# A change to a kernel

A Trainium2 kernel in raw Bass. Each change is traced through the code before it is run; then its result is given, and at the end why.

## The inputs

From the reference program:

~~~python
D_MODEL = 1024
BATCH = 1
SEQ = 256
DEPTH = 1
M_HEADS = 4
M_HEAD_DIM = D_MODEL // (2 * M_HEADS)
M_CHUNK = 64
CONV_W = 4
A_HEADS = 8
A_KV_GROUPS = 2
A_HPG = A_HEADS // A_KV_GROUPS
A_HEAD_DIM = D_MODEL // (2 * A_HEADS)
CMP_BLOCK = 32
CMP_STRIDE = 16
SEL_BLOCK = 64
SEL_TOP_N = 16
WINDOW = 512
Q_BLOCK = 128
FORCED_BONUS = 1e3
NUM_BUCKETS = 32
MAX_DISTANCE = 128
N_EXPERTS = 32
TOP_K = 4
D_EXPERT = D_MODEL
SWIGLU_LIMIT = 7.0
SWIGLU_ALPHA = 1.702
EXPERT_ROWS = 128
EPS = 1e-6
D_MIX = M_HEADS * M_HEAD_DIM + A_HEADS * A_HEAD_DIM
SPLIT_SIZES = (
    M_HEADS * M_HEAD_DIM,
    M_HEADS * M_HEAD_DIM,
    M_HEADS * M_HEAD_DIM,
    M_HEADS * M_HEAD_DIM,
    M_HEADS,
    M_HEADS,
    A_HEADS * A_HEAD_DIM,
    A_KV_GROUPS * A_HEAD_DIM,
    A_KV_GROUPS * A_HEAD_DIM,
    A_KV_GROUPS * A_HEAD_DIM,
    A_KV_GROUPS * A_HEAD_DIM,
    A_KV_GROUPS * A_HEAD_DIM,
    A_KV_GROUPS * A_HEAD_DIM,
    A_HEADS * 3,
)
D_IN = sum(SPLIT_SIZES)
DEPTH_2 = 2
def setup_inputs(seed=0):
    out = dict(first_inputs(seed))
    for name, value in second_inputs(seed + 1).items():
        if name != "x":
            out[name + "_2"] = value
    return out
def setup_inputs(seed=0):
    import zlib
    import numpy as np
    out = dict(_drawn_inputs(seed))
    spreads = {}
    factors = {'g_post_ffn': 3.16,
     'pos_cmp_k': 8.0,
     'b_router': 3.717,
     'b_up': 8.0,
     'b_down': 8.0,
     'q_norm_g_2': 8.0,
     'k_norm_g_2': 7.055,
     'lambda_q1_2': 3.279,
     'subln_g_2': 4.251,
     'b_rg_2': 8.0,
     'b_ig_2': 8.0,
     'rec_norm_g_2': 3.858,
     'norm_ffn_g_2': 3.72}
    for name, (base, spread) in spreads.items():
        noise = np.random.default_rng([zlib.crc32(name.encode()), seed]).standard_normal(out[name].shape)
        drawn = base * np.exp(spread * noise) if base else spread * noise
        out[name] = __import__('jax').numpy.asarray(drawn.astype(out[name].dtype))
    for name, factor in factors.items():
        out[name] = (out[name] * factor).astype(out[name].dtype)
    return out
~~~

## The kernel

This version passes the check below. Parts that the changes do not touch are left out, as marked.

~~~python
import math
from contextlib import ExitStack
import numpy as np
import concourse.bass as bass
from concourse import mybir
F32 = mybir.dt.float32
I32 = mybir.dt.int32
ALU = mybir.AluOpType
ACT = mybir.ActivationFunctionType
AX_X = mybir.AxisListType.X
P = 128
D = 1024
CHUNKS = D // P
S = 256
# ... lines 15 to 41 left out
SLOTS, SLOT = 13, 2048
EARLY_SLOTS = 8
# ... lines 44 to 56 left out
    half = BUCKETS // 2
# ... lines 58 to 61 left out
def constants():
# ... lines 63 to 82 left out
    cos, sin = np.ones((P, 3, HD2), np.float32), np.zeros((P, 3, ROPE), np.float32)
# ... lines 84 to 99 left out
ROWS1 = dict(b_ada=48, g_pre_mix=8, g_post_mix=8, g_pre_ffn=8, g_post_ffn=8, conv_qk=32)
# ... lines 101 to 118 left out
        self.eng.wait_ge(self.sem, self.base + self.n)
def early_order():
    order, ada = [("ada", j) for j in range(8)], 8
    for j in range(13):
        order.append(("w_in", j))
        if j in PAIR_AFTER:
            order += [("ada", ada), ("ada", ada + 1)]
            ada += 2
    return order + [("ada", j) for j in range(ada, 24)] + [("w_out", j) for j in range(4)]
PAIR_AFTER = (1, 3, 5, 7, 8, 10, 12)
EARLY = early_order()
EARLY_AT = {k: n for n, k in enumerate(EARLY)}
N_EARLY = len(EARLY)
W_IN_COLS = [0, 256, 512, 768, C_KC, C_QA, C_QA + 256, C_KS, C_KW, 1024, 1280, 1536, 1792]
def filled_before(slot):
    return sum(1 for n in range(N_EARLY) if n % EARLY_SLOTS == slot)
# ... lines 135 to 141 stand in the diff
cmp_scored cmp_logit cmp_exp cmp_prob cmp_turned cmp_pt scored max_ready prob_ready prob_scaled
p_turned pt_ready pv_made ya_ready y_made y_out sq_y_ready y_summed x1_ready
var_ready y_var n2_var n2_sq n2_summed h2_turned h2_rows routed logits_ready logit_exp_in logit_exp gates_ready
placed listed list_turned table_ready biases_in gates_turned gates_t steps_v steps_a ada_used cmp_w_in rows_copied c_in c_turned params2_in params2_turned lam_in lam_exp lam_made lru_log""".split()
PASS_SEMS = """sel_ready hot_ready pg_ready bias_used u_free sig_ready act_ready gathered x_rows
scattered x_copied x_turned pg_turned pg_rows act_turned act_t y_rows acc_done steps""".split()
AGAIN = {
    "m_sq": ("params_turned", 1), "m_summed": ("params_ready", 1), "m_root": ("x_turned", 1), "m_y": ("trel_made", 1),
    "m_x": ("residual_ready", 1), "n_sq": ("trel_copied", 1), "n_summed": ("cmp_bias_made", 1),
    "n_root": ("cmp_bias_ready", 1), "n_h": ("bias_turned", 1), "xr_made": ("z_made", 15), "xr_out": ("z_out", 15),
    "gt_made": ("bias_ready", 1), "gt_out": ("sq_ready", 1), "rows_made": ("norm_summed", 1), "rows_sq": ("var_ready", 1),
    "rows_summed": ("rstd_ready", 1), "rows_root": ("c_sig", 1), "rows_free": ("c_silu", 1), "roped": ("ada_made", 1),
    "rows_turned": ("ada_rest_made", 1), "qk_in": ("mod_ready", 1), "xc_ready": ("h_ready", 8),
    "gates_made": ("h2_ready", 8), "gates_sig": ("scored", 8), "lru_exp": ("max_ready", 8), "mult_in": ("prob_ready", 8),
    "mult_out": ("prob_scaled", 8), "gelu_in": ("p_turned", 8), "gelu_sig": ("pt_ready", 8), "rec_sq": ("pv_made", 8),
    "rec_mean": ("conv_ready", 4), "rec_root": ("conv_sig", 4), "rec_ready": ("qk_ready", 4), "v_made": ("kcv_ready", 1),
# ... lines 158 to 167 left out
def build(nc, x, c, w_ada, b_ada, g_pre_mix, g_post_mix, g_pre_ffn, g_post_ffn, w_in, b_gates, conv_qk,
# ... lines 169 to 174 left out
    r1, n1 = rows_at(ROWS1, 0)
    r2, n2 = rows_at(ROWS2, n1)
    pos_at = n1 + n2
    n_cols = pos_at + 64
    trel = nc.dram_tensor("bias_by_distance", (AH, 384), F32)
    with ExitStack() as ctx:
        def sb(name, shape, dt=F32, stack=ctx):
            return stack.enter_context(nc.sbuf_tensor(name, shape, dt))
        s = {n: ctx.enter_context(nc.semaphore(n)) for n in SEMS}
        slot_in = [ctx.enter_context(nc.semaphore(f"slot_in{i}")) for i in range(SLOTS)]
        pb = [ctx.enter_context(nc.psum_tensor(f"bank{i}", [P, 512], F32)) for i in range(8)]
        ring = sb("ring", [P, SLOTS, SLOT])
        cst = sb("cst", [P, cwidth])
        C = {n: cst[:, a:a + w] for n, (a, w) in cat.items()}
        PC = sb("param_cols", [P, n_cols])
        xT = sb("xT", [P, CHUNKS, T2])
        ones = sb("ones", [P, P])
# ... lines 192 to 197 left out
        mod = sb("modulation", [P, 48])
        gt1 = sb("gt1", [P, CHUNKS])
        gt2 = sb("gt2", [P, CHUNKS])
        A2 = sb("A2", [P, CHUNKS])
# ... lines 202 to 213 left out
        PR1 = b1("param_rows1", [n1, P])
        PR2 = b1("param_rows2", [n2, P])
# ... lines 216 to 221 left out
        spare = ring[:, EARLY_SLOTS:SLOTS, :].rearrange("p a n -> p (a n)")
        spare_at = [0]
        def in_spare(n):
            a = spare_at[0]
            spare_at[0] += n
            assert spare_at[0] <= (SLOTS - EARLY_SLOTS) * SLOT
# ... lines 228 to 235 left out
        in_spare((SLOTS - EARLY_SLOTS - 1) * SLOT - spare_at[0])
        MR = in_spare(2 * 512).rearrange("p (a n) -> p a n", a=2)
# ... lines 238 to 240 left out
        sc = b1("silu_c", [P, CHUNKS])
        share = b1("share", [P, 1])
# ... lines 243 to 302 left out
        def slab_src(kind, j):
            if kind == "ada":
# ... lines 305 to 311 left out
        MOD_AT = 400
        def mod_bank(p):
            return 6 + p % 2 if p < 4 else 7
        def slab(slot, k, n):
            return ring[:, slot, 0:k * n].rearrange("p (k n) -> p k n", k=k)
        def early_used(n):
            kind, j = EARLY[n]
            return (s["ada_used"], j + 1) if kind == "ada" else (s["z_made"], j + 3) if kind == "w_in" else (s["y_made"], j + 1)
        N_PARAM, N_PARAM2, N_SMALL = 6 + 4, 9, 3 + 2 + 4
        def sync_block1(sp):
# ... lines 322 to 326 left out
            rows = dict(b_ada=b_ada[0].rearrange("(r p) -> r p", p=P), g_pre_mix=g_pre_mix[0].rearrange("(r p) -> r p", p=P),
                        g_post_mix=g_post_mix[0].rearrange("(r p) -> r p", p=P), g_pre_ffn=g_pre_ffn[0].rearrange("(r p) -> r p", p=P),
                        g_post_ffn=g_post_ffn[0].rearrange("(r p) -> r p", p=P),
# ... lines 330 to 337 left out
            for n, (kind, j) in enumerate(EARLY):
                if n == 1:
                    sp.dma_start(cst[:, at_ident + P:cwidth], consts[:, at_ident + P:cwidth]).then_inc(s["consts_in"], 16)
                if n >= EARLY_SLOTS:
                    sp.wait_ge(*early_used(n - EARLY_SLOTS))
                sp.dma_start(slab(n % EARLY_SLOTS, CHUNKS, 256), slab_src(kind, j)).then_inc(slot_in[n % EARLY_SLOTS], 16)
        def scalar_loads(act):
# ... lines 345 to 352 left out
            for name, src in rows.items():
                a = r2[name] - n1
# ... lines 355 to 359 left out
        def gpsimd_block1(pool):
            pool.memset(rbx[BUCKETS:BUCKETS + 1, :], NEG).then_inc(s["const_ready"], 1)
            pool.wait_ge(s["const_ready"], 1)
            pool.memset(ones[:], 1.0).then_inc(s["const_ready"], 1)
# ... lines 364 to 366 left out
            pool.memset(share[:], 1.0 / 32).then_inc(s["const_ready"], 1)
# ... lines 368 to 373 left out
        def scalar_block1(act):
# ... lines 375 to 379 left out
            act.activation(sc[:], pb[4][:, 448:448 + CHUNKS], ACT.Sigmoid).then_inc(s["c_sig"], 1)
# ... lines 381 to 388 left out
            root("norm_summed", pb[5], "var_ready")
# ... lines 390 to 454 left out
            act.activation(GW[:, 2, :], GW[:, 1, :], ACT.Ln, bias=ones[0:MH, 0:1]).then_inc(s["gate_log"], 1)
# ... lines 456 to 496 left out
                act.wait_ge(s["y_made"], j + 1)
                act.activation(hv[:, 2 * j:2 * j + 2, :], pb[j][:].rearrange("p (k n) -> p k n", k=2), ACT.Copy).then_inc(s["y_out"], 1)
            root("y_summed", pb[4], "y_var")
            root("n2_summed", pb[5], "n2_var")
            for b in range(4):
                act.wait_ge(s["h2_turned"], b + 1)
                act.activation(h2[:, b // 2, 512 * (b % 2):512 * (b % 2) + 512], pb[b][:], ACT.Copy).then_inc(s["h2_rows"], 1)
            act.wait_ge(s["logit_exp_in"], 1)
            act.activation(RW[:, 4, :, :], RW[:, 3, :, :], ACT.Exp).then_inc(s["logit_exp"], 1)
            act.wait_ge(s["lam_in"], 1)
            act.activation(lam_sum[:, 1:2], lam_sum[:, 0:1], ACT.Exp).then_inc(s["lam_exp"], 1)
            st(act.activation(lru_c[:, 1, :], lru_c[:, 0, :], ACT.Exp))
            act.activation(lru_c[:, 2, :], lru_c[:, 1, :], ACT.Ln, bias=ones[:, 0:1]).then_inc(s["lru_log"], 1)
            act.wait_ge(s["gates_turned"], 1)
            act.activation(gtT[:], pb[5][0:E, 0:S], ACT.Copy).then_inc(s["gates_t"], 1)
        def vector_block1(dve):
            st = Steps(dve, s["steps_v"])
# ... lines 514 to 521 stand in the diff
            tt(sqv, xv, xv, ALU.mult).then_inc(s["sq_ready"], 1)
            dve.wait_ge(s["var_ready"], 1)
            dve.reciprocal(rstd[:, 0:S], rstd[:, 0:S]).then_inc(s["rstd_ready"], 1)
            modulation_rows(0)
            dve.wait_ge(s["params_turned"], 1)
            dve.tensor_copy(PC[:, 0:n1], pb[4][:, 0:n1])
            dve.tensor_copy(PC[:, pos_at:n_cols], pb[4][:, n1:n1 + 64]).then_inc(s["params_ready"], 1)
            modulation_rows(1)
            dve.wait_ge(s["rstd_ready"], 1)
            st(tt(sqv, xv, spread(rstd[:, 0:S], CHUNKS), ALU.mult))
            dve.wait_ge(s["cmp_bias_made"], 1)
            dve.tensor_copy(CB[:], pb[0][:, 0:240]).then_inc(s["cmp_bias_ready"], 1)
            modulation_rows(2)
            modulation_rows(3)
            dve.wait_ge(s["params_ready"], 1)
            dve.wait_ge(s["trel_out"], 16)
            dve.wait_ge(s["ada_made"], 1)
            st(tt(mod[:, 0:16], pb[4][:, MOD_AT:MOD_AT + 16], PC[:, 0:16], ALU.add))
            st(stt(A1[:], mod[:, 8:16], 1.0, pc("g_pre_mix", CHUNKS), ALU.add, ALU.mult))
            for k in range(CHUNKS):
                ts(hv[:, k, :], sqv[:, k, :], A1[:, k:k + 1], mod[:, k:k + 1], ALU.mult, ALU.add).then_inc(s["h_ready"], 1)
            def conv(j):
                dve.wait_ge(s["z_out"], 3 + j)
                cw = lambda w, ch: PC[:, r1["conv_qk"] + 8 * w + ch:r1["conv_qk"] + 8 * w + ch + 1]
                for w in (3, 2, 1, 0):
                    for ch in (2 * j, 2 * j + 1):
                        src = ZC[:, ch, w:w + S]
                        if w == 3:
                            ins = ts(CV[:, ch, :], src, cw(w, ch), None, ALU.mult)
                        else:
                            ins = stt(CV[:, ch, :], src, cw(w, ch), CV[:, ch, :], ALU.mult, ALU.add)
# ... lines 553 to 561 left out
            modulation_rows(4)
            conv(2)
            conv(3)
            modulation_rows(5)
            dve.wait_ge(s["z_out"], 7)
            for kv in range(2):
                for half in range(2):
                    for g in range(AG):
                        rows_g = slice(AD * g, AD * g + AD)
                        for odd in range(2):
                            a = pos_at + CMP_BLOCK * kv + CMP_STRIDE * half + odd
                            data = KCV[rows_g, kv, :].rearrange("p (j m odd) -> p j m odd", m=PAIRS_L, odd=2)[:, :, :, odd]
                            ins = tt(KP[AD * odd:AD * odd + AD, kv, half, g, :, :], data,
                                     spread(PC[rows_g, a:a + CMP_STRIDE - 1:2], S // CMP_STRIDE), ALU.add)
            ins.then_inc(s["kcv_ready"], 1)
            silu(0)
            modulation_rows(6)
            silu(1)
            modulation_rows(7)
            silu(2)
            modulation_rows(8)
            f, ig = GR[:, 1, :], GR[:, 0, :]
            st(stt(GW[:, 0, :], f, -1.0, f, ALU.mult, ALU.min))
# ... lines 585 to 592 stand in the diff
            st(dve.tensor_tensor_scan(GW[:, 4, :], row1, GW[:, 3, :], 0.0, ALU.mult, ALU.add))
            st(tt(GW[:, 5, :], ig, GW[:, 4, :], ALU.subtract))
            st(dve.tensor_tensor_scan(MM[:, 0, :], row1, GW[:, 5, :], -3.0e38, ALU.mult, ALU.max))
            tt(MM[:, 1, :], MM[:, 0, :], GW[:, 4, :], ALU.add).then_inc(s["rows_ready"], 1)
# ... lines 597 to 609 stand in the diff
                    dve.wait_ge(s["w_ready"], h - 1)
                ts(DE[:, h % 2, 0:S], pb[h][:, 0:S], aC[:, h:h + 1], 0.0, ALU.subtract, ALU.max)
                ts(DE[:, h % 2, S:384], pb[h][:, P:S], aC[:, MH + h:MH + h + 1], 0.0, ALU.subtract, ALU.max)\
                    .then_inc(s["decay_in"], 1)
            def weights(h):
                dve.wait_ge(s["qk_made"], h + 1)
                dve.wait_ge(s["decay_masked"], h + 1)
                if h >= 2:
                    dve.wait_ge(s["num_made"], h - 1)
                stt(WT[:, h % 2, :], pb[4 + h % 2][:, 0:384], MD ** -0.5, DE[:, h % 2, :], ALU.mult, ALU.mult)\
                    .then_inc(s["w_ready"], 1)
            def head_out(h):
                dve.wait_ge(s["num_made"], h + 1)
                dve.wait_ge(s["floor_ready"], h + 1)
                bank = pb[6 + h % 2]
                dd = DD[:, h % 2, :]
                st(stt(dd, bank[:, S:2 * S], -1.0, EN[:, h % 2, :], ALU.mult, ALU.max))
                st(tt(dd, bank[:, S:2 * S], dd, ALU.max))
                st(dve.reciprocal(dd, dd))
                st(tt(dd, dd, SO[:, h, :], ALU.mult))
                tt(yv[:, h, :], bank[:, 0:S], dd, ALU.mult).then_inc(s["ym_ready"], 1)
            decay(0)
            decay(1)
            weights(0)
            for h in range(MH):
                if h + 1 < MH:
                    weights(h + 1)
# ... lines 637 to 642 stand in the diff
                         CB[:, 120 * par:120 * par + 120].rearrange("p (a i) -> p a i", i=NCMP), ALU.add)
            st(ins)
            st(dve.tensor_reduce(CM[:, 0, :], CL[:], AX_X, ALU.max))
            st(ts(CM[:, 0, :], CM[:, 0, :], -1.0e29, None, ALU.max))
            tt(CL[:], CL[:], spread_last(CM[:, 0, :], NCMP), ALU.subtract).then_inc(s["cmp_logit"], 1)
            dve.wait_ge(s["cmp_exp"], 1)
            st(dve.tensor_reduce(CM[:, 1, :], CL[:], AX_X, ALU.add))
            st(ts(CM[:, 1, :], CM[:, 1, :], 1.0e-30, None, ALU.max))
            st(dve.reciprocal(CM[:, 2, :], CM[:, 1, :]))
            for par in range(2):
                gate = GA[:].rearrange("p q (hh par b) -> p par q hh b", par=2, b=3)[:, par, :, :, 0]
                ins = tt(CM[:, 3, 8 * par:8 * par + 8].rearrange("p (q hh) -> p q hh", q=2),
                         CM[:, 2, 8 * par:8 * par + 8].rearrange("p (q hh) -> p q hh", q=2), gate, ALU.mult)
            st(ins)
            tt(CL[:], CL[:], spread_last(CM[:, 3, :], NCMP), ALU.mult).then_inc(s["cmp_prob"], 1)
            def pair_logits(p):
# ... lines 659 to 666 left out
            def pair_scale(p):
                br = p % 2
                a, b = 2 * p, 2 * p + 2
                dve.wait_ge(s["prob_ready"], p + 1)
                st(dve.reciprocal(SM[:, a:b, :], SM[:, a:b, :]))
                for side, h in enumerate(heads_of(p)):
                    g = 3 * h + 1 + br
                    ins = tt(SM[:, 2 * p + side, :], SM[:, 2 * p + side, :], GA[:, :, g], ALU.mult)
                st(ins)
                for side in range(2):
                    u, rows = 2 * p + side, prob_rows(p, side)
                    ts(rows[:, 0:P], rows[:, 0:P], SM[:, u, 0:1], None, ALU.mult)
                    ins = ts(rows[:, P:384], rows[:, P:384], SM[:, u, 1:2], None, ALU.mult)
                ins.then_inc(s["prob_scaled"], 1)
            pair_logits(0)
            pair_logits(1)
            for p in range(PAIRS):
# ... lines 684 to 689 stand in the diff
                tt(sqv[:, 2 * j:2 * j + 2, :], part, part, ALU.mult).then_inc(s["sq_y_ready"], 1)
            def square(k):
                dve.wait_ge(s["x1_ready"], k + 1)
                tt(sqv[:, k, :], xv[:, k, :], xv[:, k, :], ALU.mult).then_inc(s["n2_sq"], 1)
            dve.wait_ge(s["y_var"], 1)
            st(dve.reciprocal(rstd[:, 0:S], rstd[:, 0:S]))
            st(tt(sqv, hv, spread(rstd[:, 0:S], CHUNKS), ALU.mult))
            for k in range(CHUNKS):
                stt(xv[:, k, :], sqv[:, k, :], gt1[:, k:k + 1], xv[:, k, :], ALU.mult, ALU.add).then_inc(s["x1_ready"], 1)
                if k >= 1:
                    square(k - 1)
            square(CHUNKS - 1)
            dve.wait_ge(s["n2_var"], 1)
            st(dve.reciprocal(rstd[:, 0:S], rstd[:, 0:S]))
            st(tt(sqv, xv, spread(rstd[:, 0:S], CHUNKS), ALU.mult))
            for k in range(CHUNKS):
                ts(hv[:, k, :], sqv[:, k, :], A2[:, k:k + 1], mod[:, 24 + k:25 + k], ALU.mult, ALU.add).then_inc(s["h2_ready"], 1)
# ... lines 707 to 716 left out
            for t in range(TT):
                ins = dve.tensor_tensor_scan(RW[:, 2, t, :], ones[:, 0:E], RW[:, 1, t, :], 0.0, ALU.mult, ALU.add)
            st(ins)
            st(ts(RS[:, 0, :], RS[:, 0, :], -1.0, float(TOPK), ALU.mult, ALU.add))
# ... lines 721 to 724 left out
            dve.sem_inc(s["logits_ready"], 1)
# ... lines 726 to 734 left out
            lru = PC[:, r2["lru_L_2"]:r2["lru_L_2"] + 8]
            st(tt(LQ[:], LQ[:], LK[:], ALU.mult))
            dve.tensor_reduce(lam_sum[:, 0:1], LQ[:], AX_X, ALU.add)
            stt(lru_c[:, 0, :], lru, -1.0, lru, ALU.mult, ALU.min).then_inc(s["lam_in"], 1)
            for l in range(L2):
                a = r2["subln_g_2"] + l
                ts(gains[:, l:l + 1], PC[:, a:a + 1], 1.0 - LAM_INIT[l], None, ALU.mult)
            dve.wait_ge(s["placed"], 1)
            places = pb[7][:, 0:2 * E].rearrange("p (t e) -> p t e", t=TT)
            st(stt(pmx[:, :, 0:E], places, 1.0, picked, ALU.add, ALU.mult))
            st(ts(pmx[:, :, 0:E], pmx[:, :, 0:E], -1.0, None, ALU.add))
            for b in range(1, BLOCKS):
                ins = ts(pmx[:, :, E * b:E * b + E], pmx[:, :, 0:E], -float(CAP * b), None, ALU.add)
            dve.wait_ge(s["lru_log"], 1)
            st(stt(lru_c[:, 0, :], lru, 0.0, lru_c[:, 2, :], ALU.min, ALU.subtract))
            ts(lru_c[:, 1, :], lru_c[:, 0, :], LRU_C, None, ALU.mult)
            ts(lru_c[:, 2, :], lru_c[:, 0, :], -LRU_C, None, ALU.mult)
            dve.wait_ge(s["lam_made"], 1)
            for l in range(L2):
                ts(lam[:, l:l + 1], pb[4][:, l:l + 1], -1.0, -LAM_INIT[l], ALU.mult, ALU.add)
# ... lines 755 to 757 left out
            for b in range(1, BLOCKS):
                ins = ts(by_expert[:, :, b], over[:, 5, 0:E], float(CAP * b), None, ALU.is_gt)
            st(ins)
            st(dve.tensor_tensor_scan(over[:, 1, :], ones[:, 0:OVER], over[:, 0, :], 0.0, ALU.mult, ALU.add))
            st(stt(over[:, 2, :], over[:, 1, :], C["number"][:, 0:1], over[:, 0, :], ALU.is_equal, ALU.mult))
            st(tt(over[:, 3, :], over[:, 2, :], C["column"][:, 0:OVER], ALU.mult))
            dve.tensor_reduce(pickc[:], over[:, 3, :], AX_X, ALU.add).then_inc(s["listed"], 1)
            dve.wait_ge(s["list_turned"], 1)
            items = lists[0:1, 0, :]
            st(dve.tensor_copy(items, pb[6][0:1, 256:256 + ITEMS + 1]))
            st(ts(lists[0:1, 1, :], items, float(E), -float(E), ALU.is_ge, ALU.mult))
            for b in range(2, BLOCKS):
                st(ts(lists[0:1, 2, :], items, float(E * b), -float(E), ALU.is_ge, ALU.mult))
                st(tt(lists[0:1, 1, :], lists[0:1, 1, :], lists[0:1, 2, :], ALU.add))
            st(tt(lists[0:1, 3, :], items, lists[0:1, 1, :], ALU.add))
            dve.sem_inc(expert_used, EXPERT_SLABS)
            done_by = over[0:1, 1, :].rearrange("p (e b) -> p e b", b=BLOCKS)[:, :, BLOCKS - 1]
            dve.tensor_copy(table[0:1, 0, :], items)
            dve.tensor_copy(table[0:1, 1, :], lists[0:1, 3, :])
            dve.tensor_copy(table[0:1, 2, 0:E], done_by).then_inc(s["table_ready"], 1)
        def tensor_block1(pe):
            mm, tp = pe.matmul, pe.transpose
            ident = C["ident"]
            def arrive(n):
# ... lines 782 to 790 stand in the diff
                    w = arrive(EARLY_AT["ada", j])
                    for k in range(CHUNKS):
                        g = 32 * (k % 4)
                        ins = mm(bank[g:g + 32, 256 * (j % 2):256 * (j % 2) + 256], sc[:, k:k + 1].broadcast_to([P, 32]), w[:, k, :],
# ... lines 795 to 804 stand in the diff
            pe.wait_ge(s["x_in"], 32)
            for t in range(TT):
                for k in range(CHUNKS):
                    tp(pb[2 * t + k // 4][:, P * (k % 4):P * (k % 4) + P], xin[:, t, P * k:P * k + P], ident)
            for k in range(CHUNKS):
                ins = tp(pb[5][:, META * k:META * k + META], metain[:, P * k:P * k + P], ident[0:META, 0:META])
            ins.then_inc(s["x_turned"], 1)
            pe.wait_ge(s["const_ready"], 6)
            pe.wait_ge(s["sq_ready"], 1)
            for k in range(CHUNKS):
                ins = mm(pb[5][:, 0:S], mean_d[:], sqv[:, k, :], start=(k == 0), stop=(k == CHUNKS - 1))
            ins.then_inc(s["norm_summed"], 1)
            pe.wait_ge(s["c_silu"], 1)
            modulation(0)
            pe.wait_ge(s["params_in"], 16 * N_PARAM)
            tp(pb[4][:, 0:n1], PR1[:], ident[0:n1, 0:n1])
            tp(pb[4][:, n1:n1 + 64], POSR[:], ident[0:64, 0:64]).then_inc(s["params_turned"], 1)
# ... lines 822 to 826 left out
            modulation(1)
# ... lines 828 to 835 left out
            modulation_columns(0)
            modulation(2)
            modulation_columns(1)
            modulation(3)
            modulation_columns(2)
            modulation_columns(3).then_inc(s["ada_made"], 1)
# ... lines 842 to 850 left out
            def columns(dst, w, first=False):
                for k in range(CHUNKS):
                    if first:
                        pe.wait_ge(s["h_ready"], k + 1)
# ... lines 855 to 858 left out
                    ins = mm(dst, hv[:, k, P * t:P * t + P], w(k), start=(k == 0), stop=(k == CHUNKS - 1))
                return ins
            pe.wait_ge(s["bias_ready"], 1)
            pe.wait_ge(s["small_in"], 16 * N_SMALL)
            columns(unit(0)[0:MH, 0:S], lambda k: wg[:, k, 0:4], first=True)
            columns(pb[0][0:MH, S:2 * S], lambda k: wg[:, k, 4:8]).then_inc(s["z_made"], 1)
            for t in range(TT):
                ins = rows(unit(1)[:, 24 * t:24 * t + 24], lambda k: wga[:, k, :], t)
            ins.then_inc(s["z_made"], 1)
            def column_unit(u, j):
                w = arrive(EARLY_AT["w_in", j])
                bank = unit(u)
                for m in range(2):
                    ins = columns(bank[:, S * m:S * m + S], lambda k: w[:, k, P * m:P * m + P])
                ins.then_inc(s["z_made"], 1)
            def next_pair(j):
                if j in PAIR_AFTER:
# ... lines 876 to 882 stand in the diff
            for br in range(2):
                w = arrive(EARLY_AT["w_in", 7 + br])
                bank = unit(9 + br)
                columns(bank[:, 0:S], lambda k: w[:, k, 0:P])
                for t in range(TT):
                    ins = rows(bank[:, S + P * t:S + P * t + P], lambda k: w[:, k, P:2 * P], t)
                ins.then_inc(s["z_made"], 1)
                next_pair(7 + br)
            pe.wait_ge(s["kcv_ready"], 1)
            pe.wait_ge(s["cmp_w_in"], 16 * 2)
            for half in range(2):
                for m in range(PAIRS_L):
                    i = PAIRS_L * half + m
                    block = KP[:, :, half, :, half:half + NCMP, m]
                    mm(pb[5][0:AD, 0:AG * NCMP], WCK[:, i, :], block[:, 0, :, :], start=(i == 0), stop=(i == CMP_STRIDE - 1))
                    for g in range(AG):
                        ins = mm(pb[6][32 * g:32 * g + NCMP, 0:AD], block[:, 1, g, :], WCV[:, i, :], start=(i == 0), stop=(i == CMP_STRIDE - 1),
                                 skip_group_check=True)
            ins.then_inc(s["cmp_made"], 1)
            for j in range(2):
                w = arrive(EARLY_AT["w_in", 9 + j])
                bank = unit(11 + j)
                for t in range(TT):
                    ins = rows(bank[:, S * t:S * t + S], lambda k: w[:, k, :], t)
                ins.then_inc(s["z_made"], 1)
                next_pair(9 + j)
# ... lines 909 to 920 stand in the diff
                ins = tp(pb[6][:, MH * t:MH * t + MH], GW[:, 5, P * t:P * t + P], ident[0:MH, 0:MH])
            ins.then_inc(s["a_turned"], 1)
            pe.wait_ge(s["z_out"], 15)
            for h in range(MH):
                mm(pb[h][:], C["pick"][0:MH, P * h:P * h + P], MM[:].rearrange("h a n -> h (a n)"), start=True, stop=True)\
                    .then_inc(s["rows_spread"], 1)
            pe.wait_ge(s["qk_ready"], 4)
            pe.wait_ge(s["a_ready"], 1)
            def qk(h):
                if h >= 2:
                    pe.wait_ge(s["w_ready"], h - 1)
                bank = pb[4 + h % 2]
                mm(bank[:, 0:S], CV[:, 4 + h, 0:P], CV[:, h, :], start=True, stop=True)
                mm(bank[:, S:384], CV[:, 4 + h, P:S], CV[:, h, P:S], start=True, stop=True).then_inc(s["qk_made"], 1)
            def numden(h):
                pe.wait_ge(s["w_ready"], h + 1)
                if h >= 2:
                    pe.wait_ge(s["ym_ready"], h - 1)
                bank, w = pb[6 + h % 2], WT[:, h % 2, :]
                mm(bank[:, 0:S], VM[:, 0, P * h:P * h + P], w[:, 0:S], start=True, stop=False)
                mm(bank[:, P:S], VM[:, 1, P * h:P * h + P], w[:, S:384], start=False, stop=True)
# ... lines 942 to 948 stand in the diff
                    qk(h + 1)
                numden(h)
            pe.wait_ge(s["floor_ready"], 4)
            pe.wait_ge(s["decay_in"], 4)
            half = lambda h: slice(AD * (h % 2), AD * (h % 2) + AD)
            for h in range(AH):
                for t in range(TT):
                    a = NCMP * (4 * t + h // 2)
                    ins = mm(pb[h % 2][:, a:a + NCMP], QT[half(h), h // 2, P * t:P * t + P], KC[half(h), h // 4, :], start=True, stop=True)
            ins.then_inc(s["cmp_scored"], 1)
            pe.wait_ge(s["cmp_prob"], 1)
            for h in range(AH):
                for t in range(TT):
                    ins = tp(pb[h // 2][0:NCMP, S * (h % 2) + P * t:S * (h % 2) + P * t + P], CL[:, 8 * (h % 2) + 4 * t + h // 2, :], ident)
            ins.then_inc(s["cmp_turned"], 1)
            def scores(p):
# ... lines 965 to 995 left out
                ins.then_inc(s["pv_made"], 1)
            pe.wait_ge(s["cmp_pt"], 1)
            pe.wait_ge(s["ym_ready"], 4)
            scores(0)
            scores(1)
            for p in range(PAIRS):
                if p + 2 < PAIRS:
                    scores(p + 2)
                turn(p)
                if p >= 1:
                    values(p - 1)
            values(PAIRS - 1)
            def y_mean(j):
                pe.wait_ge(s["sq_y_ready"], j + 1)
                for k in (2 * j, 2 * j + 1):
                    ins = mm(pb[4][:, 0:S], mean_d[:], sqv[:, k, :], start=(k == 0), stop=(k == CHUNKS - 1), skip_group_check=True)
# ... lines 1012 to 1017 stand in the diff
                        ins = mm(pb[j][:, S * m:S * m + S], w[:, k, P * m:P * m + P], yv[:, k, :], start=(k == 0), stop=(k == CHUNKS - 1))
                ins.then_inc(s["y_made"], 1)
                if j >= 2:
                    y_mean(j - 2)
            y_mean(2)
            y_mean(3).then_inc(s["y_summed"], 1)
            for k in range(CHUNKS):
                pe.wait_ge(s["n2_sq"], k + 1)
                ins = mm(pb[5][:, 0:S], mean_d[:], sqv[:, k, :], start=(k == 0), stop=(k == CHUNKS - 1))
            ins.then_inc(s["n2_summed"], 1)
            for t in range(TT):
                for k in range(CHUNKS):
                    if t == 0:
                        pe.wait_ge(s["h2_ready"], k + 1)
                    mm(pb[6][:, E * t:E * t + E], hv[:, k, P * t:P * t + P], wr[:, k, :], start=(k == 0), stop=False)
                ins = mm(pb[6][:, E * t:E * t + E], ones[0:1, :], brr[:], start=False, stop=True)
# ... lines 1034 to 1042 left out
            mm(pb[7][:, E:2 * E], ones[:], m0, start=True, stop=False)
            mm(pb[7][:, E:2 * E], C["before"], m1, start=False, stop=True)
            mm(pb[7][:, 2 * E:3 * E], ones[:], m0, start=True, stop=False)
            mm(pb[7][:, 2 * E:3 * E], ones[:], m1, start=False, stop=True).then_inc(s["placed"], 1)
# ... lines 1047 to 1063 left out
        def expert_slab(e, j):
# ... lines 1065 to 1067 left out
            return slab(j, 2, D), w_down[0, e, r:r + 2 * P, :].rearrange("(a p) n -> p a n", p=P)
        def sync_experts(sp):
            for j in FIRST:
                if j < EARLY_SLOTS:
                    sp.wait_ge(*early_used(max(n for n in range(N_EARLY) if n % EARLY_SLOTS == j)))
                elif j == EARLY_SLOTS:
# ... lines 1074 to 1076 left out
                sp.dma_start(dst, src).then_inc(slot_in[j], 16)
            sp.wait_ge(s["table_ready"], 1)
            with sp.Fori(1, E) as e:
                before = sp.value_load(table[0:1, 2, bass.ds(e - 1, 1)], min_val=1, max_val=ITEMS)
                for j in range(EXPERT_SLABS):
                    sp.wait_ge(expert_used, EXPERT_SLABS * before + (j + 1))
                    dst, src = expert_slab(e, j)
                    sp.dma_start(dst, src).then_inc(slot_in[j], 16)
        def tensor_pass(pe, q, count):
            mm, tp, ident = pe.matmul, pe.transpose, C["ident"]
            def arrived(j, e):
                return slot_in[j], 16 * (filled_before(j) + 1) + 16 * e
# ... lines 1089 to 1112 left out
            with pe.Fori(0, count) as i:
# ... lines 1114 to 1143 left out
                for k in range(CHUNKS):
                    if k % 2 == 0:
                        pe.wait_ge(*arrived(8 + k // 2, e))
                    w = slab(8 + k // 2, 2, D)[:, k % 2, :]
# ... lines 1148 to 1186 left out
        def vector_pass(dve, q, count):
            ts = dve.tensor_scalar
            place = lambda i: pass_place(dve, i)
            expert = lambda i: pass_expert(dve, i)
            def select(j):
                for t in range(TT):
                    ins = ts(psel[:, t, :], C["iota"][:, 0:CAP], pmx[:, t, bass.ds(j, 1)], None, ALU.is_equal)
# ... lines 1194 to 1198 left out
            dve.sem_inc(q["u_free"], 1)
            dve.sem_inc(q["pg_turned"], 1)
            select(place(0))
            one_hot(expert(0))
            with dve.Fori(0, count) as i:
# ... lines 1204 to 1209 left out
                for t in range(TT):
                    ins = ts(pg[:, t, :], C["iota"], pmx[:, t, bass.ds(j, 1)], gx[:, t, bass.ds(j, 1)], ALU.is_equal, ALU.mult)
                ins.then_inc(q["pg_ready"], 1)
                dve.wait_ge(expert_used, EXPERT_SLABS * i + EXPERT_SLABS + 8)
                ts(gl[:], bankU0[:], LIMIT, None, ALU.min)
                ts(ln[:], bankU1[:], LIMIT, -LIMIT, ALU.min, ALU.max).then_inc(q["u_free"], 1)
# ... lines 1216 to 1311 left out
        def sync_block2(sp):
            last = EXPERT_SLABS * passes(sp)
            for n in range(L2 * LAYER_SLABS):
# ... lines 1315 to 1317 left out
                elif n < EXPERT_SLABS:
                    sp.wait_ge(expert_used, last + (n + 1))
                k, w, src = layer_slab(l, i)
                sp.dma_start(slab(n % SLOTS, k, w), src.rearrange("(k p) n -> p k n", p=P)).then_inc(slot_in[n % SLOTS], 16)
# ... lines 1322 to 1327 left out
        def tensor_block2(pe):
            mm, tp, ident = pe.matmul, pe.transpose, C["ident"]
            for k in range(CHUNKS):
                pe.wait_ge(*at("m_y", k // 2 + 1))
                ins = mm(pb[0][:, 0:S], ones[:], sq[:, k, 0:S], start=(k == 0), stop=(k == CHUNKS - 1))
            ins.then_inc(t2["m_summed"], 1)
            def mean_part(bank, k, n, sem, count, done):
                pe.wait_ge(*at(sem, count))
                ins = mm(pb[bank][:, 0:n], ones[:], sq[:, k, 0:n], start=(k == 0), stop=(k == CHUNKS - 1), skip_group_check=True)
                if k == CHUNKS - 1:
                    ins.then_inc(t2[done], 1)
            def slab_in(l, i):
                slot = i % SLOTS
                before = filled_before(slot) + (E if slot < EXPERT_SLABS else 0)
                pe.wait_ge(slot_in[slot], 16 * (before + 4 * l + i // SLOTS + 1))
                return slab(slot, 8, 256) if i < 36 else slab(slot, 11, P)
            for l in range(L2):
# ... lines 1345 to 1471 left out
                for c in range(4):
                    ins = mm(pb[0][:, 0:n], ones[:], sq[:, 4 + c, 0:n], start=(c == 0), stop=(c == 3))
# ... lines 1474 to 1583 left out
        def scalar_block2(act):
# ... lines 1585 to 1592 left out
            for k in range(CHUNKS):
                act.wait_ge(*at("m_x", k + 1))
                act.activation(yT[:, k, :], xT[:, k, :], ACT.Copy, scale=PC[:, r2["norm_mix_g_2"] + k:r2["norm_mix_g_2"] + k + 1]).then_inc(t2["n_u"], 1)
                act.activation(sq[:, k, :], xT[:, k, :], ACT.Square).then_inc(t2["n_sq"], 1)
            for l in range(L2):
# ... lines 1598 to 1600 left out
                def lru_sigmoid(c):
                    a = (2, 4, 6, 2)[c]
                    act.wait_ge(*at("gates_made", 4 * l + c + 1))
                    act.activation(RG[:, c, :], pb[a][:, 0:T2], ACT.Sigmoid, bias=PC[:, r2["b_rg_2"] + 4 * l + c:r2["b_rg_2"] + 4 * l + c + 1])
                    act.activation(IG[:, c, :], pb[a + 1][:, 0:T2], ACT.Sigmoid, bias=PC[:, r2["b_ig_2"] + 4 * l + c:r2["b_ig_2"] + 4 * l + c + 1])\
# ... lines 1606 to 1717 left out
                for k in range(CHUNKS):
                    act.wait_ge(*at("out2_added", 8 * l + k + 1))
                    act.activation(hT[:, k, 0:n], xT[:, k, 0:n], ACT.Copy, scale=PC[:, r2["norm_ffn_g_2"] + 8 * l + k:r2["norm_ffn_g_2"] + 8 * l + k + 1])\
# ... lines 1721 to 1734 left out
                if l + 1 < L2:
                    for k in range(CHUNKS):
                        act.wait_ge(*at("down_added", 8 * l + k + 1))
                        gain = r2["norm_mix_g_2"] + 8 * (l + 1) + k
                        act.activation(yT[:, k, :], xT[:, k, :], ACT.Copy, scale=PC[:, gain:gain + 1]).then_inc(t2["n_u"], 1)
# ... lines 1740 to 1743 left out
        def vector_block2(dve):
            tt, ts, stt = dve.tensor_tensor, dve.tensor_scalar, dve.scalar_tensor_tensor
            st = Steps(dve, t2["steps2"])
            for k in range(CHUNKS):
                dve.wait_ge(*at("m_y", k // 2 + 1))
                ts(hv[:, k, :], pb[4 + k // 2][:, S * (k % 2):S * (k % 2) + S], gt2[:, k:k + 1], None, ALU.mult)
# ... lines 1750 to 1760 left out
            for l in range(L2):
                n = NEEDED[l]
                col = lambda name, k: PC[:, r2[name] + k:r2[name] + k + 1]
# ... lines 1764 to 1767 left out
                for j, scale, g in ((0, 1.0, GQ[:, 1, l, :]), (2, HD2 ** -0.5, GQ[:, 0, l, :])):
                    stt(TA[:, j:j + 2, :], cos[:, 0:2, :], scale, spread(g, 2), ALU.mult, ALU.mult)
                    stt(TB[:, j:j + 2, low], sin[:, 0:2, low], scale, spread(g[:, high], 2), ALU.mult, ALU.mult)
                    stt(TB[:, j:j + 2, high], sin[:, 0:2, high], scale, spread(g[:, low], 2), ALU.mult, ALU.mult)
# ... lines 1772 to 1780 left out
                for k in range(CHUNKS):
                    stt(hT[:, k, :], xT[:, k, :], col("norm_mix_g_2", 8 * l + k), rstd[:], ALU.mult, ALU.mult).then_inc(t2["n_h"], 1)
# ... lines 1783 to 1785 left out
                for pair in range(2):
                    dve.wait_ge(*at("xr_out", 4 * l + 2 * pair + 2))
                    for w in (3, 2, 1, 0):
                        for c in (2 * pair, 2 * pair + 1):
                            src, cw = XR[:, c, w:w + T2], col("conv_w_2", 16 * l + 4 * w + c)
                            if w == 3:
                                ins = ts(XC[:, c, :], src, cw, col("conv_b_2", 4 * l + c), ALU.mult, ALU.add)
                            else:
                                ins = stt(XC[:, c, :], src, cw, XC[:, c, :], ALU.mult, ALU.add)
# ... lines 1795 to 1802 left out
                st(ts(inner, inner, 0.044715, 1.0, ALU.mult, ALU.add))
# ... lines 1804 to 1827 left out
                stt(FSv, WORK, 1.0, FSv, ALU.add, ALU.mult).then_inc(t2["mult_in"], 1)
# ... lines 1829 to 1859 left out
                def mix(h):
# ... lines 1861 to 1863 left out
                    st(ts(sums[:, 2:4], sums[:, 2:4], minus, None, ALU.mult))
                    ts(p[:, 0:144], p[:, 0:144], sums[:, 0:1], None, ALU.mult)
                    st(ts(p[:, 144:416], p[:, 144:416], sums[:, 1:2], None, ALU.mult))
                    stt(p[:, 0:128], q[:, 0:128], sums[:, 2:3], p[:, 0:128], ALU.mult, ALU.add)
                    stt(PM[:, h % 2, 0:META], q[:, 128:144], sums[:, 2:3], p[:, 128:144], ALU.mult, ALU.add)
                    stt(p[:, 144:400], q[:, 144:400], sums[:, 3:4], p[:, 144:400], ALU.mult, ALU.add)
                    stt(PM[:, h % 2, 32:32 + META], q[:, 400:416], sums[:, 3:4], p[:, 400:416], ALU.mult, ALU.add).then_inc(t2["mixed2"], 1)
# ... lines 1871 to 1877 left out
                if l == 0:
                    dve.wait_ge(*at("tail_prob", 1))
                    st(dve.reciprocal(SMT[:], SMT[:]))
                    st(ts(SMT[:, 1:2], SMT[:, 1:2], minus, None, ALU.mult))
                    st(ts(PL[:, 0, :], PL[:, 0, :], SMT[:, 0:1], None, ALU.mult))
                    stt(PL[:, 2, :], PL[:, 1, :], SMT[:, 1:2], PL[:, 0, :], ALU.mult, ALU.add).then_inc(t2["tail_mixed"], 1)
# ... lines 1884 to 1887 left out
                for c in range(4):
                    ins = stt(yT[:, 4 + c, 0:n], XC[:, c, 0:n], col("rec_norm_g_2", 4 * l + c), rstd[:, 0:n], ALU.mult, ALU.mult)
# ... lines 1890 to 1905 left out
                for t in tiles:
# ... lines 1907 to 1909 left out
                    ts(yT[:, 0:4, P * t:P * t + m], src, gains[:, l:l + 1], None, ALU.mult).then_inc(t2["att_ready"], 1)
# ... lines 1911 to 1918 left out
                for k in range(CHUNKS):
                    ins = stt(yT[:, k, 0:n], xT[:, k, 0:n], col("norm_ffn_g_2", 8 * l + k), rstd[:, 0:n], ALU.mult, ALU.mult)
# ... lines 1921 to 1976 left out
_INS = ['x', 'c', 'w_ada', 'b_ada', 'g_pre_mix', 'g_post_mix', 'g_pre_ffn', 'g_post_ffn', 'w_in', 'b_gates', 'conv_qk',
# ... lines 1978 to 2000 left out
~~~

## The check

Each version is built for the chip and then run in the instruction-level simulator with its race detector on. The run must end, and the outputs must be finite and agree with the reference within bounds. A version can fail by a data race, a semaphore race, a deadlock, NaN or inf, wrong values, a read of memory that it has not written, or a refusal by the build. The simulator fills memory that was never written with NaN and refuses most reads of bytes that still belong to an earlier tile.

## Change 1, to the kernel above

~~~diff
--- before.py
+++ after.py
@@ -135,7 +135,7 @@
 SEMS = """consts_in params_in x_in bias_rows_in small_in slab_used
 params_turned params_ready x_turned residual_ready trel_made trel_out trel_copied bias_read
 cmp_bias_made cmp_bias_ready bias_turned bias_ready
-sq_ready norm_summed rstd_ready c_sig c_silu ada_made ada_rest_made mod_ready h_ready h2_ready
+sq_ready norm_summed rstd_ready c_sig c_silu ada_made ada_cols params2_read ada_rest_made mod_ready h_ready h2_ready
 z_made z_out conv_ready conv_sig qk_ready kcv_ready cmp_made cmp_out const_ready
 gate_abs gate_log rows_ready a_turned a_ready rows_spread decay_in decay_ready decay_masked
 floor_ready qk_made w_ready num_made ym_ready
@@ -514,8 +514,27 @@
             tt, ts, stt = dve.tensor_tensor, dve.tensor_scalar, dve.scalar_tensor_tensor
             pc = lambda name, n: PC[:, r1[name]:r1[name] + n]
             def modulation_rows(p):
-                dve.wait_ge(s["ada_used"], 2 * p + 2)
-                dve.tensor_copy(MR[:, p % 2, :], pb[mod_bank(p)][:]).then_inc(s["rows_copied"], 1)
+                if p < 4:
+                    dve.wait_ge(s["ada_used"], 2 * p + 2)
+                    dve.tensor_copy(MR[:, p % 2, :], pb[mod_bank(p)][:]).then_inc(s["rows_copied"], 1)
+                    return
+                if p >= 6:
+                    dve.wait_ge(s["ada_cols"], p - 5)
+                n = [EARLY_AT["ada", 2 * p + half] for half in range(2)]
+                w = [slab(m % EARLY_SLOTS, CHUNKS, 256) for m in n]
+                for m in n:
+                    dve.wait_ge(slot_in[m % EARLY_SLOTS], 16 * (m // EARLY_SLOTS + 1))
+                for k in range(CHUNKS):
+                    for half in range(2):
+                        acc = MR[:, p % 2, 256 * half:256 * half + 256]
+                        if k:
+                            ins = stt(acc, w[half][:, k, :], sc[:, k:k + 1], acc, ALU.mult, ALU.add)
+                        else:
+                            ins = ts(acc, w[half][:, k, :], sc[:, k:k + 1], None, ALU.mult)
+                        if k == CHUNKS - 1:
+                            ins.then_inc(s["ada_used"], 1)
+                    if k < CHUNKS - 1:
+                        st(ins)
             dve.wait_ge(s["c_sig"], 1)
             tt(sc[:], sc[:], pb[4][:, 448:448 + CHUNKS], ALU.mult).then_inc(s["c_silu"], 1)
             dve.wait_ge(s["residual_ready"], 1)
@@ -585,8 +604,6 @@
             dve.sem_inc(s["gate_abs"], 1)
             modulation_rows(9)
             silu(3)
-            modulation_rows(10)
-            modulation_rows(11)
             dve.wait_ge(s["gate_log"], 1)
             st(stt(GW[:, 3, :], f, 0.0, GW[:, 2, :], ALU.min, ALU.subtract))
             row1 = ones[0:MH, 0:1].broadcast_to([MH, S])
@@ -597,13 +614,8 @@
             dve.wait_ge(s["a_turned"], 1)
             dve.tensor_copy(aC[:], pb[6][:, 0:2 * MH]).then_inc(s["a_ready"], 1)
             dve.wait_ge(s["a_ready"], 1)
-            dve.wait_ge(s["ada_rest_made"], 1)
-            st(tt(mod[:, 16:48], pb[4][:, MOD_AT + 16:MOD_AT + 48], PC[:, 16:48], ALU.add))
             dve.wait_ge(s["params2_turned"], 1)
-            dve.tensor_copy(PC[:, n1:pos_at], pb[5][:, 0:n2])
-            tt(gt1[:], mod[:, 16:24], pc("g_post_mix", CHUNKS), ALU.mult)
-            tt(gt2[:], mod[:, 40:48], pc("g_post_ffn", CHUNKS), ALU.mult)
-            stt(A2[:], mod[:, 32:40], 1.0, pc("g_pre_ffn", CHUNKS), ALU.add, ALU.mult).then_inc(s["mod_ready"], 1)
+            dve.tensor_copy(PC[:, n1:pos_at], pb[5][:, 0:n2]).then_inc(s["params2_read"], 1)
             def decay(h):
                 dve.wait_ge(s["rows_spread"], h + 1)
                 if h >= 2:
@@ -637,6 +649,8 @@
                 head_out(h)
                 if h + 2 < MH:
                     decay(h + 2)
+            modulation_rows(10)
+            modulation_rows(11)
             dve.wait_ge(s["cmp_scored"], 1)
             for par in range(2):
                 ins = tt(CL[:, 8 * par:8 * par + 8, :], pb[par][:, 0:120].rearrange("p (a i) -> p a i", i=NCMP),
@@ -684,6 +698,11 @@
                 pair_scale(p)
                 if p + 2 < PAIRS:
                     pair_logits(p + 2)
+            dve.wait_ge(s["ada_rest_made"], 1)
+            st(tt(mod[:, 16:48], pb[4][:, MOD_AT + 16:MOD_AT + 48], PC[:, 16:48], ALU.add))
+            tt(gt1[:], mod[:, 16:24], pc("g_post_mix", CHUNKS), ALU.mult)
+            tt(gt2[:], mod[:, 40:48], pc("g_post_ffn", CHUNKS), ALU.mult)
+            stt(A2[:], mod[:, 32:40], 1.0, pc("g_pre_ffn", CHUNKS), ALU.add, ALU.mult).then_inc(s["mod_ready"], 1)
             for j in range(4):
                 dve.wait_ge(s["y_out"], j + 1)
                 part = hv[:, 2 * j:2 * j + 2, :]
@@ -782,9 +801,7 @@
                 pe.wait_ge(slot_in[n % EARLY_SLOTS], 16 * (n // EARLY_SLOTS + 1))
                 return slab(n % EARLY_SLOTS, CHUNKS, 256)
             def modulation(p):
-                if p >= 4:
-                    pe.wait_ge(s["rows_copied"], p)
-                elif p >= 2:
+                if p >= 2:
                     pe.wait_ge(s["rows_copied"], p - 1)
                 bank = pb[mod_bank(p)]
                 for j in (2 * p, 2 * p + 1):
@@ -795,10 +812,15 @@
                                  start=(k < 4), stop=(k >= 4), skip_group_check=True)
                     ins.then_inc(s["ada_used"], 1)
             def modulation_columns(p):
-                pe.wait_ge(s["rows_copied"], p + 1)
+                if p < 4:
+                    pe.wait_ge(s["rows_copied"], p + 1)
+                else:
+                    pe.wait_ge(s["ada_used"], 2 * p + 2)
                 for i in range(4):
                     a = MOD_AT + 4 * p + i
-                    ins = mm(pb[4][:, a:a + 1], MR[:, p % 2, P * i:P * i + P], share[:], start=True, stop=True)
+                    ins = mm(pb[4][:, a:a + 1], MR[:, p % 2, P * i:P * i + P], share[:] if p < 4 else ones[:, 0:1], start=True, stop=True)
+                if 4 <= p < 11:
+                    ins.then_inc(s["ada_cols"], 1)
                 return ins
             pe.wait_ge(s["c_in"], 32)
             tp(pb[4][:, 448:448 + CHUNKS], CR[:], ident[0:CHUNKS, 0:CHUNKS]).then_inc(s["c_turned"], 1)
@@ -876,7 +898,6 @@
                     p = 4 + PAIR_AFTER.index(j)
                     if p > 4:
                         modulation_columns(p - 1)
-                    modulation(p)
             for j in range(7):
                 column_unit(2 + j, j)
                 next_pair(j)
@@ -909,12 +930,9 @@
             for j in range(2):
                 column_unit(13 + j, 11 + j)
                 next_pair(11 + j)
-            modulation_columns(10)
-            modulation(11)
             pe.wait_ge(s["params2_in"], 16 * N_PARAM2)
             pe.wait_ge(s["cmp_out"], 1)
             tp(pb[5][:, 0:n2], PR2[:], ident[0:n2, 0:n2]).then_inc(s["params2_turned"], 1)
-            modulation_columns(11).then_inc(s["ada_rest_made"], 1)
             pe.wait_ge(s["rows_ready"], 1)
             pe.wait_ge(s["params_ready"], 1)
             for t in range(TT):
@@ -942,7 +960,7 @@
                 mm(bank[:, S:2 * S], ones[:], w[:, 0:S], start=True, stop=False)
                 mm(bank[:, S + P:2 * S], ones[:], w[:, S:384], start=False, stop=True).then_inc(s["num_made"], 1)
             pe.wait_ge(s["cmp_out"], 1)
-            pe.wait_ge(s["mod_ready"], 1)
+            pe.wait_ge(s["params2_read"], 1)
             qk(0)
             for h in range(MH):
                 if h + 1 < MH:
@@ -1012,6 +1030,9 @@
                 return ins
             pe.wait_ge(s["ya_ready"], 4)
             for j in range(4):
+                if j == 2:
+                    modulation_columns(10)
+                    modulation_columns(11).then_inc(s["ada_rest_made"], 1)
                 w = arrive(EARLY_AT["w_out", j])
                 for m in range(2):
                     for k in range(CHUNKS):
~~~

### Trace

1. Hunks in order.
   - SEMS gains `ada_cols` and `params2_read`.
   - `modulation_rows(p)` for p >= 4 now computes on the Vector engine from ring slabs and `sc` into `MR[:, p % 2]`, and increments `ada_used`.
   - `modulation_rows(10)` and `(11)` move behind the head loop.
   - The `mod`/`gt1`/`gt2`/`A2` block moves behind the pair loop. The copy from `pb[5]` now increments `params2_read`.
   - PE `modulation` loses its p >= 4 branch. `modulation_columns` waits on `ada_used`, uses `ones` and increments `ada_cols`.
   - `next_pair` drops `modulation(p)`.
   - Columns 10 and 11 move to j == 2 of the y loop. The wait before `qk(0)` becomes `params2_read`.

2. Arithmetic. The old form put a k-sum over g = 32*(k%4) row groups in a bank, each value repeated on 32 partitions, so `share` = 1/32 recovers the sum. The new form gives `acc[p, n]` = sum over k of w[p,k,n]*sc[p,k], and `mm(..., MR, ones[:, 0:1])` sums the 128 partitions with weight 1. The totals agree. `ones` is memset to 1.0, and PE has passed `const_ready` 6. All operands are fp32 in SBUF, `sc[:, k:k+1]` is a [P,1] scalar, and `acc` is 256 wide like `w[half][:, k, :]`.

3. Slab order. EARLY gives ada0-7 at n=0-7, w_in0,1 at 8,9, ada8,9 at 10,11, w_in2,3 at 12,13, ada10,11 at 14,15, w_in4,5 at 16,17, ada12,13 at 18,19, w_in6,7 at 20,21, ada14,15 at 22,23, w_in8 at 24, ada16,17 at 25,26, w_in9,10 at 27,28, ada18,19 at 29,30, w_in11,12 at 31,32, ada20-23 at 33-36, w_out at 37-40.
   - For p=4 the wait is `slot_in[2]`, `slot_in[3]` >= 32, the second fill.
   - For p=11, n=35,36 (slots 3,4) the wait is 80, the fifth fill.
   - Each refill waits on `early_used` of its predecessor, so no later DMA shares the count early.

4. Can the refill overtake a Vector read? n=18 waits `ada_used` >= 9, which sits on half 0 at k=7. Half-0 reads for k=0..6 were issued earlier, and each k is closed by `st(ins)` on half 1 behind it in a queue the Trainium skill's PSUM page calls strict FIFO. The same `st` covers the read of `acc` at k+1.

5. Two engines now increment `ada_used`. PE gives 1..8 and the Vector engine 9..24. The Vector engine waited for 8 in `modulation_rows(3)` before adding, and its own increments are in order, so each threshold names one increment.

6. `MR` reuse.
   - p=4 writes half 0, last read by columns(2). p=5 writes half 1, read by columns(3). The Vector engine already passed `ada_made`, set by columns(3).
   - p=6 waits `ada_cols` 1 = columns(4); p=9 waits 4 = columns(7); p=11 waits 6 = columns(9). Each is the last reader of that half.
   - The write-to-read direction is `ada_used` >= 2p+2, set on the last writes of both halves.

7. `sc` is written by the Vector engine with `c_silu` and read by it at p=4. PE waited `c_silu` before modulation(0), and the Vector engine waited `ada_used`, so the same-engine read is ordered, as the skill's VectorE page requires.

8. Deadlock, z phase. The PE waits are columns(4) at j=3 (10), (5) at j=5 (12), (6) at j=7 (14), (7) at j=8 (16), (8) at j=10 (18), (9) at j=12 (20). Earlier each waited `rows_copied` p+1, produced at the same Vector positions. New edges go through the SP queue:
   - n=18,19 need rows(4); n=22,23 need rows(5); n=26,27 need rows(6); n=30,31 need rows(7); n=33,34 need rows(8); n=37,38 need rows(9).
   - rows(6) reads n=18,19, so it needs rows(4). rows(7) reads 22,23, so rows(5). rows(8) reads 25,26, so z_made 8 and rows(6). rows(9) reads 29,30, so z_made 10 and rows(7); PE increments z_made 10 before it blocks in columns(6).
   - rows(9) also needs columns(7), which waits rows(7). No edge points forward.
   - silu's internals and the scalar order are left out, but rows(6) followed silu(0) before as well.

9. Deadlock, late part. rows(10) needs n=33,34 and columns(8). rows(11) needs z_made 12 and 13 and columns(9). All are finished before the head work. w_out0..3 wait `ada_used` 19 and 20 and z_made 14 and 15. The Vector engine then waits `ada_rest_made` after the pairs. PE reaches j == 2 needing only `ya_ready` 4, w_out0 and w_out1, and `ada_used` 24; `y_mean(0)` comes after. No cycle.

10. Removed waits. `mod_ready` before `qk(0)` protected Vector reads of `pb[4]` and `pb[5]`. Now `params2_read` covers the `pb[5]` copy, and the `pb[4]` read has moved later. The copy is also ordered with later Vector reads of `PC`, through PE's wait and `qk_made`. Without PE's old `rows_copied` waits, bank 7 was last copied at rows(3), and columns(3) waited `rows_copied` 4.

11. Does `pb[4][:, 416:448]` survive? Columns 4..9 fill 416..439 in the z phase. `qk(h)` writes 0:256 and 256:384. Its `start` clears bits, not data, by the skill's PSUM page. `rows_spread` uses banks 0-3, numden 6 and 7, cmp scores 0 and 1, cmp turns 0-3. `turn` and `values` are left out, so whether they write above column 400 of bank 4 cannot be read. A turned 384-wide side would stay below 400, but this is not printed.

12. Is the late read in conflict? After columns(11) PE writes `pb[2]`, then `y_mean(0)` writes `pb[4][:, 0:S]` behind `sq_y_ready` 1. The Vector engine increments that after `st(tt(mod...))`, so the read is complete. The columns' `start=True` falls before the mean group opens in bank 4, so its bits are not cleared mid-group.

13. Does `gt1` reach its reader? It is written before the squares. `sq_y_ready`, `y_summed` and `y_var` stand between it and `stt(xv...)`. `A2` and `mod[:, 24+k]` are later still.

14. `MR` lifetime. It starts at spare offset 4*SLOT, which is slot 12. Down slabs end at slot 8 + 3 = 11, so expert prefetch appears to leave slot 12 alone. The block 2 fill of slot 12 follows `table_ready`, later than the last column read. Expert fills of slots 1-4 wait `ada_used` 21..24.

15. Reused counts. `ada_rest_made` and `mod_ready` still end at 1. `rows_copied` now ends at 4; no printed AGAIN entry uses it, and some entries are left out. SEMS goes from 104 to 106 with 13 slot semaphores beside it; the full total cannot be formed.

16. No fault is found. The riskiest access is the late read `pb[4][:, MOD_AT + 16:MOD_AT + 48]`. It is closed against the mean by `pe.wait_ge(s["sq_y_ready"], j + 1)`, while its survival through the unprinted pair banks stays the main doubt (wrong values if it fails). A pass is the forecast.

Verdict before the run: it passes the check (chance of passing: 77 in 100).

### Result

The version passed the check.

## Why change 1 passed

A near version failed with a data race:

~~~text
RaceCondition: Single-core race (core 0)
READ(ring) without proper synchronization with prior op WRITE(ring) which is DVE instruction #52, but this READ is only synchronized with DVE instructions through #51.
[cut]
~~~

From that version to this one:

~~~diff
--- before.py
+++ after.py
@@ -536,5 +536,4 @@
                     if k < CHUNKS - 1:
                         st(ins)
-                dve.sem_inc(s["rows_copied"], 1)
             dve.wait_ge(s["c_sig"], 1)
             tt(sc[:], sc[:], pb[4][:, 448:448 + CHUNKS], ALU.mult).then_inc(s["c_silu"], 1)
@@ -814,5 +813,8 @@
                     ins.then_inc(s["ada_used"], 1)
             def modulation_columns(p):
-                pe.wait_ge(s["rows_copied"], p + 1)
+                if p < 4:
+                    pe.wait_ge(s["rows_copied"], p + 1)
+                else:
+                    pe.wait_ge(s["ada_used"], 2 * p + 2)
                 for i in range(4):
                     a = MOD_AT + 4 * p + i
~~~

The easiest place to break is the hand-over of `MR`, which lies in `ring`, from the Vector engine to `mm(pb[4][:, a:a + 1], MR[:, p % 2, P * i:P * i + P], ...)`. `st(ins)` is skipped at k = 7, so the two final `stt` writes, one per 256-wide half, need their own signal.

Here each carries `ins.then_inc(s["ada_used"], 1)`, and the reader waits `pe.wait_ge(s["ada_used"], 2 * p + 2)`. For p = 4 that is 10. `modulation_rows(3)` already waited for 8, so 9 and 10 can come only from the two final writes.

In the near version the reader waited on `rows_copied`, raised by a separate `dve.sem_inc(s["rows_copied"], 1)` behind those writes. The message reports a READ of `ring` ordered only through DVE #51 while the WRITE is #52. Likely #52 is the half-0 write at k = 7 and the reader is this `mm`, since exactly those lines differ.

The message supplies the deciding rule: a read must be synchronised with the writing engine's instructions through the write itself, not only through the one before it. The Trainium skill's PSUM page gives the chip's form: an increment belongs on the producing engine instruction, because a trailing sequencer instruction does not signal completion.

In the other direction, `dve.wait_ge(s["ada_cols"], p - 5)` keeps p = 6 from overwriting half 0 before the p = 4 columns have read it.

The trace in hindsight. The forecast was right. Step 6 decided it: "`ada_used` >= 2p+2, set on the last writes of both halves". Step 5 supports it by showing that each count has one source.

Step 15 is false in "SEMS goes from 104 to 106": the printed names number 102 before and 104 after.

Step 11 rested on the left-out `turn` and `values`, step 8 on the left-out silu and scalar order, step 14 on unprinted slab ranges ("appears to leave slot 12 alone"), and step 15 on left-out AGAIN entries. The pass settles these doubts for the simulator's check only; a run on a chip is not run.

To carry over. When a multi-instruction Vector computation replaces a single copy, check that the semaphore its reader waits on is incremented by the last writing instructions themselves, not by a separate `sem_inc` behind them when `st` is skipped on those writes.
